# A change to a kernel

A Trainium2 kernel in raw Bass. Each change is traced through the code before it is run; then its result is given, and at the end why.

## The inputs

From the reference program:

~~~python
D_MODEL = 1024
BATCH = 1
SEQ = 512
DEPTH = 1
GRID_W = 64
CTX_LEN = 256
F_GROUPS = 4
F_GROUP_DIM = 128
F_WIDTH = F_GROUPS * F_GROUP_DIM
DN_HEADS = 8
DN_HEAD_DIM = 128
DN_WIDTH = DN_HEADS * DN_HEAD_DIM
DN_CHUNK = 64
SHORT_CONV = 5
N_DIR = 2
N_BRANCH = 2
COL_A = 0
COL_B = COL_A + N_DIR * DN_HEADS
COL_K = COL_B + N_DIR * DN_HEADS
COL_V = COL_K + DN_WIDTH
COL_Q = COL_V + DN_WIDTH
COL_Z = COL_Q + DN_WIDTH
COL_F = COL_Z + DN_WIDTH
COL_G = COL_F + F_WIDTH
IN_COLS = COL_G + N_BRANCH * D_MODEL
PEER_HEADS = 8
PEER_N_KEYS = 128
PEER_EXPERTS = PEER_N_KEYS * PEER_N_KEYS
PEER_KEY_DIM = 256
PEER_TOPK = 16
PEER_TOKEN_BLOCK = 128
N_MOD = 6
DEEPNORM_ALPHA = (2 * DEPTH) ** 0.25
DEEPNORM_BETA = (8 * DEPTH) ** -0.25
LN_EPS = 1e-6
RMS_EPS = 1e-6
L2_EPS = 1e-6
kernel_name = "hybrid_fnet_deltanet_peer_dit_layer"
_drawn_inputs = setup_inputs
def setup_inputs(seed: int = 0) -> dict:
    key = jax.random.key(seed)
    ks = jax.random.split(key, 20)
    def nrm(k, shape, s):
        return jax.random.normal(k, shape, jnp.float32) * s
    dir_shape = (DEPTH, N_DIR, DN_HEADS)
    dt = jnp.exp(jax.random.uniform(ks[9], dir_shape, jnp.float32, math.log(1e-3), math.log(1e-1)))
    return {
        'x': nrm(ks[0], (BATCH, SEQ, D_MODEL), 1.0),
        'c': nrm(ks[1], (BATCH, D_MODEL), 1.0),
        'ctx': nrm(ks[2], (BATCH, CTX_LEN, D_MODEL), 1.0),
        'c_ctx': nrm(ks[3], (D_MODEL,), 1.0),
        'w_ada': nrm(ks[4], (DEPTH, D_MODEL, N_MOD * D_MODEL), 0.5 * D_MODEL ** -0.5),
        'b_ada': nrm(ks[5], (DEPTH, N_MOD * D_MODEL), 0.02),
        'w_in': nrm(ks[6], (DEPTH, D_MODEL, IN_COLS), D_MODEL ** -0.5),
        'conv_w': nrm(ks[7], (DEPTH, SHORT_CONV, 3 * DN_WIDTH), SHORT_CONV ** -0.5),
        'a_log': jnp.log(jax.random.uniform(ks[8], dir_shape, jnp.float32, 1.0, 16.0)),
        'dt_bias': dt + jnp.log(-jnp.expm1(-dt)),
        'dn_norm_w': 1.0 + nrm(ks[10], (DEPTH, DN_HEAD_DIM), 0.02),
        'w_four': nrm(ks[11], (DEPTH, F_WIDTH, D_MODEL), F_WIDTH ** -0.5),
        'w_dn': nrm(ks[12], (DEPTH, DN_WIDTH, D_MODEL), DN_WIDTH ** -0.5),
        'w_out': nrm(ks[13], (DEPTH, D_MODEL, D_MODEL), DEEPNORM_BETA * D_MODEL ** -0.5),
        'ln_g': 1.0 + nrm(ks[14], (DEPTH, 2, D_MODEL), 0.02),
        'ln_b': nrm(ks[15], (DEPTH, 2, D_MODEL), 0.02),
        'peer_w_query': nrm(ks[16], (DEPTH, D_MODEL, PEER_HEADS * PEER_KEY_DIM), D_MODEL ** -0.5),
        'peer_sub_keys': nrm(ks[17], (DEPTH, PEER_HEADS, 2, PEER_N_KEYS, PEER_KEY_DIM // 2),
                             (PEER_KEY_DIM // 2) ** -0.5),
        'peer_u': nrm(ks[18], (DEPTH, PEER_EXPERTS, D_MODEL), D_MODEL ** -0.5),
        'peer_v': nrm(ks[19], (DEPTH, PEER_EXPERTS, D_MODEL), DEEPNORM_BETA * PEER_HEADS ** -0.5),
    }
def setup_inputs(seed=0):
    import zlib
    import numpy as np
    out = dict(_drawn_inputs(seed))
    spreads = {}
    factors = {'ctx': 8.0,
     'c_ctx': 8.0,
     'b_ada': 6.666,
     'a_log': 5.816,
     'dt_bias': 3.064,
     'dn_norm_w': 8.0}
    for name, (base, spread) in spreads.items():
        noise = np.random.default_rng([zlib.crc32(name.encode()), seed]).standard_normal(out[name].shape)
        drawn = base * np.exp(spread * noise) if base else spread * noise
        out[name] = __import__('jax').numpy.asarray(drawn.astype(out[name].dtype))
    for name, factor in factors.items():
        out[name] = (out[name] * factor).astype(out[name].dtype)
    return out
~~~

## The kernel

This version passes the check below. Parts that the changes do not touch are left out, as marked.

~~~python
import math
from contextlib import ExitStack
import numpy as np
import concourse.bass as bass
from concourse import mybir
F32 = mybir.dt.float32
F32R = mybir.dt.float32r
U32 = mybir.dt.uint32
ACT = mybir.ActivationFunctionType
ALU = mybir.AluOpType
AX = mybir.AxisListType
P = 128
D = 1024
KB = D // P
SEQ, CTX, GRID_W = 512, 256, 64
LAT = SEQ // P
CT = CTX // P
NCH = CT + LAT
H = 8
# ... lines 20 to 23 left out
LEVELS = 7
HB = P // 2
FG = 4
# ... lines 27 to 29 left out
RMS_EPS = 1e-6
L2_EPS = 1e-6
FAR = -1.0e30
GTOK = 64
# ... lines 34 to 39 stand in the diff
G_STORE = (0, 2, 4, 5)
GL_PARTS, GQ_PARTS = 2, 3
FACTOR_PARTS = GL_PARTS + GQ_PARTS
T_HEAD = 0
T_F = T_HEAD + 4 * H
T_FOUR = T_F + FG
# ... lines 46 to 53 left out
DT = SEQ - P
# ... lines 55 to 71 left out
RING = 4
# ... lines 73 to 78 left out
C_U = C_ID + P
C_NEG = C_U + 2 * P
C_LVL = C_NEG + 2 * P
C_IDH = C_LVL + LEVELS * HB
# ... lines 83 to 89 stand in the diff
    c = np.zeros((P, C_ALL), np.float32)
    r = np.arange(P)
    c[:, C_ID:C_ID + P] = np.eye(P)
    j, i = r[:, None], r[None, :]
# ... lines 94 to 97 left out
    for lv in range(LEVELS):
# ... lines 99 to 101 left out
        near = -1.0 * (low | low.T) if lv < LEVELS - 1 else np.full((P, P), -1.0)
        c[0:HB, C_LVL + lv * HB:C_LVL + (lv + 1) * HB] = near[0:HB, 0:HB]
        c[HB:P, C_LVL + lv * HB:C_LVL + (lv + 1) * HB] = near[HB:P, HB:P]
    c[:, C_IDH:C_IDH + HB] = r[:, None] % HB == np.arange(HB)
    c[:, C_ONE:C_ONE + P] = 1.0
# ... lines 107 to 118 stand in the diff
    return ap.unsqueeze(len(shape)).to_broadcast([*shape, n])
def rep(ap, n):
    shape = [int(s) for s in ap.shape]
    return ap.unsqueeze(1).to_broadcast([shape[0], n, *shape[1:]])
class Map:
    def __init__(self, nc, at, end):
        self.nc, self.at, self.end = nc, at, end
    def branch(self):
        return Map(self.nc, self.at, self.end)
    def facing(self, other):
        self.at += (other.at - self.at) % LINE
        return self
    def __call__(self, name, shape, dt=F32):
        t = self.nc.alloc_sbuf_tensor_at(name, [P, *shape], dt, offset=self.at)
        self.at += (4 * int(np.prod(shape)) + 31) // 32 * 32
        assert self.at <= self.end, (name, self.at, self.end)
        return t
def layer_kernel(nc, A):
    stack = ExitStack()
    with stack:
        def sem(name):
            return stack.enter_context(nc.semaphore(name))
        def sems(name, n):
            return [sem(f"{name}{i}") for i in range(n)]
        bank = [stack.enter_context(nc.psum_tensor(f"bank{i}", [P, 512], F32)) for i in range(2)]
        pair = stack.enter_context(nc.psum_tensor("pair", [P, D], F32))
        bank += [pair[:, 0:512], pair[:, 512:1024]]
        bank += [stack.enter_context(nc.psum_tensor(f"bank{i}", [P, 512], F32)) for i in range(4, 8)]
        buf = Map(nc, (nc.sbuf_base + 31) // 32 * 32, nc.sbuf_usable_end)
        spent = buf.branch()
        spent.at += 4 * C_U
        cst = buf("cst", [C_ALL])
        raw = buf("raw", [2, KB * P])
        weights = buf.branch()
        w_hi = buf("w_hi", [RING, KB * P], F32R)
        row_first = buf.branch()("row_first", [ADA_FIRST * P])
        w_lo = buf("w_lo", [RING, KB * P], F32R)
        spare = buf.branch()
        hole_i = buf.branch()("hole_i", [KB, SEQ])
        lat_hi = buf("lat_hi", [KB, SEQ], F32R)
        hole_j = buf.branch()("hole_j", [KB, SEQ])
        ada_c = buf.branch()("ada_c", [4, KB * P])
# ... lines 161 to 175 left out
        def u_dir(d):
            return cst[:, C_U + d * P:C_U + (d + 1) * P]
        def neg_dir(d):
            return cst[:, C_NEG + d * P:C_NEG + (d + 1) * P]
        after = buf.branch()
        dn = buf("dn", [H, SEQ])
        buf.facing(weights)
        fou = buf.branch()
# ... lines 184 to 195 left out
        inp = buf.branch()
# ... lines 197 to 209 left out
        cv = buf("cv", [2, SEQ])
        kT = buf("kT", [NCH * P])
        qT = buf("qT", [SEQ])
        vT = buf("vT", [NCH * P])
        kk_diag = buf("kk_diag", [NCH, P])
        sqq = buf("sqq", [SEQ])
        Kn = buf("Kn", [NCH, P])
        kS = buf("kS", [NCH * P])
        Vt = buf("Vt", [NCH, P])
# ... lines 219 to 228 stand in the diff
        St = buf("St", [NDIR, 2, P])
        row = buf("row", [ADA_W])
        fT = buf.branch()("fT", [FG, SEQ])
        dY = buf("dY", [NU, P])
        Lt = buf("Lt", [NCH, P])
        sqo_t = buf("sqo_t", [SEQ])
# ... lines 235 to 241 left out
        rno = buf("rno", [LAT])
        fy_hi = ctx_hi[:, :, :].rearrange("p a b -> p (a b)").rearrange("p (a b) -> p a b", a=FG)
        fy_lo = ctx_lo[:, :, :].rearrange("p a b -> p (a b)").rearrange("p (a b) -> p a b", a=FG)
        fou.at += 4 * 2 * KB * CTX
# ... lines 246 to 253 stand in the diff
        ma = low("ma", [3, SEQ])
        assert low.at <= mer.at - 4 * KB * SEQ
        dn_hi = mer("dn_hi", [H, SEQ], F32R)
        dn_lo = mer("dn_lo", [H, SEQ], F32R)
        mg_hi = mer("mg_hi", [KB, SEQ], F32R)
        mg_lo = mer("mg_lo", [KB, SEQ], F32R)
        raw_more = after.branch()("raw_more", [2, KB * P])
        after.at += 4 * 2 * KB * P
        x1_late = after("x1_late", [2, D])
        pst = after.branch()
# ... lines 264 to 268 left out
        pst_end = pst.at
# ... lines 270 to 275 left out
        assert spent.at <= nc.sbuf_base + 4 * C_ONE
        eidT = after("eidT", [3, DT])
        gu = after("gu", [4, DT])
        keys = after.branch()
        found = keys.branch()
        sk = keys("sk", [2 * PH, P])
        qq = keys("qq", [RING, SEQ])
# ... lines 283 to 288 left out
        keys.at = max(keys.at, found.at)
# ... lines 290 to 300 left out
        g_dram = nc.dram_tensor("g_dram", (DT // GTOK, P, PK, GTOK), F32, kind="Internal").ap()
        x1_dram = nc.dram_tensor("x1_dram", (LAT, P, D), F32, kind="Internal").ap()
        gu_dram = nc.dram_tensor("gu_dram", (PK, P, DT), F32, kind="Internal").ap()
        top = buf.branch()
        top.at = (nc.sbuf_usable_end - 4 * (ROWS + 1) * D) // 32 * 32
# ... lines 306 to 331 left out
        mods_done = sem("mods_done")
# ... lines 333 to 370 left out
        xt_done = sem("xt_done")
# ... lines 372 to 384 left out
        sq_sum = sem("sq_sum")
# ... lines 386 to 390 left out
        out_done = sem("out_done")
        gc_st = sem("gc_st")
        dy_ld = sem("dy_ld")
        qts_ld = sem("qts_ld")
        ld_late, ld_gb = sem("ld_late"), sem("ld_gb")
        x1_out = sem("x1_out")
# ... lines 397 to 403 stand in the diff
        mer_mm = sem("mer_mm")
        sig = sem("sig")
        mer_v = sem("mer_v")
# ... lines 407 to 478 left out
        def flat3(t):
            return t.rearrange("p a b -> p (a b)")
        K_LAT, K_CTX, V_LAT, V_CTX, Q_LAT, Z_LAT = range(6)
        P_BANK = (2, 0, 7, 0, 1, 7)
        P_SLOT = (0, 0, 1, 1, 2, 3)
# ... lines 484 to 489 stand in the diff
            nc.tensor.matmul(out, hi, rl, start=False, stop=False)
            return nc.tensor.matmul(out, lo, rh, start=False, stop=stop)
        def w_block(slot, k):
            c = slice(k * P, (k + 1) * P)
            return w_hi[:, slot, c], w_lo[:, slot, c]
        block = stack.enter_context(nc.Block())
        @block.sync
        def _(sp_):
            def load_w(n, slot):
                sp_.dma_start(raw_at(slot), A["w"][n]).then_inc(raw_full[slot], 16)
            def load_ada(m, slot):
                sp_.dma_start(ada[:, slot, :], A["w_ada"][m]).then_inc(ada_full[slot], 16)
            sp_.dma_start(cond[:, :, :], A["cond"]).then_inc(ld_cond, 16)
            sp_.dma_start(b_ada[:, :], A["b_ada"]).then_inc(ld_cond, 16)
            for t in range(NCH):
                src = A["ctx"][t * P:(t + 1) * P, :] if t < CT else A["x"][(t - CT) * P:(t - CT + 1) * P, :]
                sp_.dma_start(xin[:, t, :], src).then_inc(ld_x[t], 16)
                sp_.dma_start(first_ada(t), A["w_ada"][t]).then_inc(ada_in[t // 4], 16)
                if t == 3:
                    sp_.dma_start(cst[:, :], A["cst"]).then_inc(ld_cst, 16)
            sp_.dma_start(ab_w[:, :, :], A["ab_w"]).then_inc(ld_ab, 16)
            sp_.dma_start(dtb[:, :], A["dtb"].partition_broadcast(P)).then_inc(ld_ab, 16)
            sp_.dma_start(alog[:, :], A["alog"].partition_broadcast(P)).then_inc(ld_ab, 16)
            for m in range(NCH, 12):
                sp_.dma_start(first_ada(m), A["w_ada"][m]).then_inc(ada_in[m // 4], 16)
            for m in range(12, ADA_FIRST):
                sp_.dma_start(first_ada(m), A["w_ada"][m]).then_inc(gu_st[m - 12], 16)
            sp_.dma_start(cw[:, :, :], A["cw"]).then_inc(ld_head, 16)
            sp_.dma_start(nrm_w[:, :], A["nrm_w"]).then_inc(ld_head, 16)
# ... lines 519 to 529 left out
            def load_decay_rows(h):
                sp_.dma_start(flat3(dY[:, :, :]), gc_dram[h].partition_broadcast(P)).then_inc(dy_ld, 16)
# ... lines 532 to 569 left out
            sp_.wait_ge(part_lo, FG + H)
# ... lines 571 to 591 left out
            def load_gl(q, slot, part):
                n = V_LOAD // GL_PARTS
                own = slice(part * n, (part + 1) * n)
                src = gu_dram.rearrange("(q i) p t -> q p i t", i=V_LOAD)
                sp_.dma_start(gl[slot][:, own, :], src[q, :, own, :]).then_inc(v_full[slot], 16)
            def load_gq(q, slot, part):
                n = DT // GTOK // GQ_PARTS
                own = slice(part * n, (part + 1) * n)
                src = g_dram.rearrange("g j (q i) t -> q j g (i t)", i=V_LOAD)
                sp_.dma_start(gq[slot][:, own, :, :].rearrange("p g i t -> p g (i t)"),
                              src[q, :, own, :]).then_inc(v_full[slot], 16)
# ... lines 603 to 645 left out
            for b in range(LAT):
# ... lines 647 to 650 left out
                sp_.dma_start(A["out"][b * P:(b + 1) * P, :], xo[:, b, :]).then_inc(st_out, 16)
            sp_.wait_ge(st_out, LAT * 16)
        @block.scalar
        def _(act):
            def hi(n, i, m, slot):
                act.wait_ge(raw_full[slot % 2], (i * m[0] + m[1]) * 16)
                nc.scalar.copy(w_hi[:, slot, :], raw[:, slot % 2, :]).then_inc(hi_done, 1)
# ... lines 658 to 660 left out
            def first_row(c):
                act.wait_ge(ada_mm, 4 * c + 4)
                nc.scalar.copy(row_first[:, c * ADA_W:(c + 1) * ADA_W], bank[3 + c][:, :]).then_inc(row_done, 1)
# ... lines 664 to 666 left out
            nc.scalar.copy(ab_hi[:, :, :], ab_w[:, :, :]).then_inc(ab_split, 1)
            nc.scalar.activation(expa[:, :], alog[:, :], ACT.Exp).then_inc(gate_act, 1)
            first_row(2)
            for k in range(KB):
                act.wait_ge(mods_done, 1 if k < KB // 2 else 2)
# ... lines 672 to 677 left out
                nc.scalar.copy(lat_hi[:, k, :], hm[:, k % 2, CTX:]).then_inc(hin_hi, 1)
                act.wait_ge(hin_lo, ctx_mod(k))
                nc.scalar.copy(ctx_hi[:, k, :], hm[:, k % 2, 0:CTX]).then_inc(hin_hi, 1)
# ... lines 681 to 688 left out
            nc.scalar.copy(abT[0:32, CTX:], bank[4][0:32, :]).then_inc(ab_split, 1)
            nc.scalar.copy(abT[0:32, 0:CTX], bank[5][0:32, 0:CTX]).then_inc(ab_split, 1)
# ... lines 691 to 701 left out
            def silu_of(n, o):
                dst, a, b = ((kT, CTX, CTX + SEQ), (kT, 0, CTX), (vT, CTX, CTX + SEQ), (vT, 0, CTX), (qT, 0, SEQ))[o]
                act.wait_ge(conv, n * 5 + (o + 1))
                nc.scalar.activation(dst[:, a:b], cv[:, o % 2, 0:b - a], ACT.Silu).then_inc(silu, 1)
            def next_hi(n, j):
                hi(None, n, (2, 3 + j // 2), j)
            def square_q(n):
                act.wait_ge(sq_sum, n)
                act.wait_ge(silu, n * 5 + 5)
                nc.scalar.activation(sqq[:, :], qT[:, :], ACT.Square, scale=math.sqrt(RMS_EPS * P)).then_inc(sq_done, 1)
# ... lines 712 to 715 left out
            def identity_x(n):
                act.wait_ge(mx_mm, n * 14)
                nc.scalar.copy(Xh[:, :, :, :].rearrange("p d c n -> p (d c) n"), rep(ident_h, NU)).then_inc(id_done, 1)
            def identity_xt(n):
                act.wait_ge(xtt_mm, n * 12)
                act.wait_ge(xt_done, n * 18)
                nc.scalar.copy(XTh[:, :, :, :].rearrange("p d c n -> p (d c) n"), rep(ident_h, NU)).then_inc(id_done, 1)
# ... lines 723 to 725 left out
            def diagonal_xt(h):
                act.wait_ge(solve, h * 12)
                act.wait_ge(xt_done, h * 18 + 12)
                for z in range(2):
                    nc.scalar.copy(XT[half(z), :, :, half(z)].rearrange("p d c n -> p (d c) n"),
                                   XTh[half(z), :, :, :].rearrange("p d c n -> p (d c) n")).then_inc(xt_done, 1)
            def silu_z(n):
                act.wait_ge(proj, n * 6 + 6)
                nc.scalar.activation(flat3(dn[:, bass.ds(n, 1), :]), bank[P_BANK[Z_LAT]][:, :], ACT.Silu).then_inc(z_done, 1)
            def keys_lat(n):
                act.wait_ge(turned, n * 4 + 2)
                act.wait_ge(kd_done, n * 3)
                nc.scalar.copy(flat3(Kn[:, CT:NCH, :]), bank[0][:, :]).then_inc(kev, 1)
            def keys_ctx(n):
                act.wait_ge(turned, n * 4 + 4)
                nc.scalar.copy(flat3(Kn[:, 0:CT, :]), bank[6][:, 0:CTX]).then_inc(kev, 1)
# ... lines 742 to 749 left out
            def square_o(h):
                act.wait_ge(o_done, h + 1)
                act.wait_ge(ssqo, h)
                nc.scalar.activation(sqo_t[:, :], bank[2][:, :], ACT.Square, scale=1.0 / math.sqrt(P)).then_inc(sqo, 1)
            def ada_row(h):
                act.wait_ge(ada_mm, h * 4 + (ADA_FIRST + 4))
                nc.scalar.copy(row[:, :], bank[5][:, :]).then_inc(row_done, 1)
            def inverse(h, fin):
                for lv in range(1, LEVELS - 1):
                    for g in range(2):
                        act.wait_ge(xt_done, h * 18 + (2 * (lv - 1) + g + 1))
# ... lines 761 to 809 left out
            nc.scalar.copy(gT[0:H * NU, :], bank[6][0:H * NU, 0:P]).then_inc(gate_act, 1)
# ... lines 811 to 833 left out
                inverse(h, True)
                next_head(h)
            inverse(H - 1, True)
            def hi_n(q, i=0, per=0):
# ... lines 838 to 843 stand in the diff
                if m == 1:
                    ada_row(H - 1)
                act.wait_ge(f_mm, m + 1)
                nc.scalar.copy(fT[:, m, :], bank[F_BANK[m % 2]][:, :]).then_inc(f_ev, 1)
# ... lines 848 to 859 stand in the diff
                act.wait_ge(f_mm, FG + m + 1)
                nc.scalar.copy(fourT[:, m, :], bank[m % 2][:, :]).then_inc(f_ev, 1)
                if m % 2:
                    hi_n(T_FOUR + RING + m // 2)
            act.wait_ge(part_lo, FG + H)
            x_rows = A["x"].rearrange("(b p) n -> p b n", p=P)
            act.dma_start(x1_late[:, :, :], x_rows[:, 2:4, :]).then_inc(ld_late, 16)
            for i in range(2):
                act.wait_ge(g2_mm, i + 1)
                nc.scalar.copy(g1row[:, i * 512:(i + 1) * 512], bank[6 + i][:, :]).then_inc(g2_ev, 1)
            with act.Fori(0, 2) as i:
                for m in range(4):
                    for t in range(2):
# ... lines 873 to 875 left out
                        hi_n(T_MERGE + RING + 3 * m + t, i, 12)
                    act.wait_ge(mer_v, i * 12 + (3 * m + 3))
                    nc.scalar.copy(mg_hi[:, bass.ds(i * 4 + m, 1), :], ma[:, 2:3, :]).then_inc(mgh, 1)
                    hi_n(T_MERGE + RING + 3 * m + 2, i, 12)
            act.wait_ge(mgl, KB)
            act.dma_start(gb[:, 0, :], A["ln"][0].partition_broadcast(P)).then_inc(ld_gb, 16)
            act.dma_start(gb[:, 1, :], A["ln"][2].partition_broadcast(P)).then_inc(ld_gb, 16)
            for i in range(2):
                act.wait_ge(g2_mm, 2 + i + 1)
                nc.scalar.copy(g2row[:, i * 512:(i + 1) * 512], bank[6 + i][:, :]).then_inc(g2_ev, 1)
            for m in range(2 * KB - 2):
                act.wait_ge(out_mm, m + 1)
                if m == 0:
                    act.dma_start(x1_early[:, :, :], x_rows[:, 0:2, :]).then_inc(ld_late, 16)
                hi_n(T_OUT + RING + m)
            def modulate(dst, src, k):
                nc.scalar.activation(dst, src, ACT.Identity, bias=mods[:, 3 * KB + k, 0:1],
                                     scale=mods[:, 4 * KB + k, 0:1]).then_inc(hin_mod, 1)
            for g in range(KB // 2):
# ... lines 895 to 898 left out
                nc.scalar.copy(lat_hi[:, 2 * g:2 * g + 2, 0:2 * P], h2[:, 2 * g:2 * g + 2, :]).then_inc(hin_hi, 1)
# ... lines 900 to 911 left out
            act.wait_ge(part_lo, FG + H + KB // 2)
            act.wait_ge(h2_tok, KB)
            act.dma_start(sk[:, :, :], A["sub_keys"]).then_inc(ld_late, 16)
# ... lines 915 to 922 left out
            with act.Fori(0, 2) as i:
                for j in range(PH):
                    act.wait_ge(q_mm, i * PH + (j + 1))
                    nc.scalar.copy(qq[:, j % RING, :], bank[j % 2][:, :]).then_inc(q_ev, 1)
# ... lines 927 to 932 left out
                    nc.scalar.copy(sc[:, j % 2, :, :].rearrange("p a b -> p (a b)"), bank[4 + j % 2][:, :]).then_inc(s_ev, 1)
# ... lines 934 to 941 left out
            nc.scalar.copy(bank[5][:, 0:P], iota).then_inc(e_free, 1)
# ... lines 943 to 954 left out
            def gate_block(i, j, first):
                act.wait_ge(gs_st[j], i * (16 * G_PARTS))
                for w in range(GTOK // 8):
# ... lines 958 to 967 left out
                    nc.scalar.copy(w_hi[:, n % RING, :], raw_at(raw_slot(n))).then_inc(hi_done, 1)
# ... lines 969 to 975 left out
            def act_c(i, y):
                act.wait_ge(cf_done, i + (y + 1))
                nc.scalar.copy(c_hi[:, y % 4, :], cf[:, y % 2, :]).then_inc(ch, 1)
            for x in range(X_END, PK):
# ... lines 980 to 982 left out
                if x == PK - 4:
                    act.dma_start(gb2[:, 0, :], A["ln"][1].partition_broadcast(P)).then_inc(ld_gb, 16)
                    act.dma_start(gb2[:, 1, :], A["ln"][3].partition_broadcast(P)).then_inc(ld_gb, 16)
# ... lines 986 to 1013 left out
        def _(pool):
# ... lines 1015 to 1041 left out
            def add_squares(f):
                pool.wait_ge(sqo, f + 1)
                pool.wait_ge(sq_done, f + 1)
                nc.gpsimd.tensor_add(sqo_t[:, :], sqo_t[:, :], sqq[:, :]).then_inc(sq_sum, 1)
            def inverse(h, fin):
# ... lines 1047 to 1049 left out
                pool.wait_ge(xt_done, h * 18 + 2)
# ... lines 1051 to 1088 left out
            def early_low(g):
                pool.wait_ge(hin_hi, 2 * KB + g + 1)
                nc.gpsimd.tensor_sub(lat_lo[:, 2 * g:2 * g + 2, 0:2 * P], h2[:, 2 * g:2 * g + 2, :],
                                     lat_hi[:, 2 * g:2 * g + 2, 0:2 * P].bitcast(F32)).then_inc(part_lo, 1)
# ... lines 1093 to 1154 left out
        def _(dve):
# ... lines 1156 to 1175 left out
            def scales(a, b):
                return nc.vector.scalar_tensor_tensor(
                    mods[:, a:b, :], bank[7][:, 2 * a:2 * b].rearrange("p (a b) -> p a b", b=2), 1.0,
                    bc(b_ada[:, a:b], 2), ALU.add, ALU.add).then_inc(mods_done, 1)
            def modulate_ctx(k):
                dve.wait_ge(mods_done, 1 if k < KB // 2 else 2)
# ... lines 1182 to 1240 left out
            def conv_of(h, o):
                kind, lat = P_KIND[o], o in (K_LAT, V_LAT, Q_LAT)
                n_row, row = (SEQ // GRID_W, GRID_W) if lat else (1, CTX)
                src = bank[P_BANK[o]][:, 0:n_row * row].rearrange("p (r n) -> p r n", r=n_row)
                dst = cv[:, o % 2, 0:n_row * row].rearrange("p (r n) -> p r n", r=n_row)
# ... lines 1246 to 1298 left out
            def first_masked(n, g):
                dve.wait_ge(lt, (n + 1) * (NG + NCH))
                for z in range(2):
                    nc.vector.tensor_tensor(W[half(z), 3 * g:3 * g + 3, :], Lt[half(z), 3 * g:3 * g + 3, half(z)],
                                            rep(cst[half(z), C_LVL:C_LVL + HB], 3), ALU.mult).then_inc(mask_t, 1)
            def first_transposed(n, g):
# ... lines 1305 to 1307 left out
                nc.vector.tensor_tensor(xt_v, xt_v, as_pairs(flat3(W[:, 3 * g:3 * g + 3, :]), 0), ALU.add).then_inc(xt_done, 1)
# ... lines 1309 to 1320 left out
            def output_norms(f, src):
                dve.wait_ge(ssqo, f + 1)
                nc.vector.tensor_scalar(ro[:, :], src, L2_EPS * RMS_EPS * P, None, ALU.add).then_inc(ro_done, 1)
            def gate_output(f):
# ... lines 1325 to 1327 left out
                nc.vector.scalar_tensor_tensor(o_h, bank[2][:, :], nrm_w[:, 0:1], o_h, ALU.mult, ALU.mult).then_inc(out_done, 1)
            def scale_output(f):
                dve.wait_ge(rbc_mm, f + 1)
                dve.wait_ge(out_done, f * 2 + 1)
                o_h = flat3(dn[:, bass.ds(f, 1), :])
                nc.vector.tensor_tensor(o_h, o_h, bank[1][:, :], ALU.mult).then_inc(out_done, 1)
            def modulation(h):
                dve.wait_ge(row_tr, h + 3)
                nc.vector.tensor_tensor(mods[:, bass.ds(h * 4 + ADA_FIRST, 4), :],
                                        bank[6][:, 0:8].rearrange("p (a b) -> p a b", b=2),
                                        bc(b_ada[:, bass.ds(h * 4 + ADA_FIRST, 4)], 2), ALU.add).then_inc(mods_done, 1)
            def inverse(h, fin):
# ... lines 1340 to 1342 left out
                for lv in range(1, LEVELS):
# ... lines 1344 to 1359 left out
                    for g in range(2):
# ... lines 1361 to 1366 left out
                        if lv < LEVELS - 1:
                            xt_v = pairs(XTh, lv, 3 * g, 3)
                            nc.vector.tensor_tensor(xt_v, xt_v, as_pairs(new, lv), ALU.add).then_inc(xt_done, 1)
                            continue
                        nc.vector.tensor_copy(XT[half(0), 1, 3 * g:3 * g + 3, half(1)],
                                              new[half(0), :].rearrange(b4, b=HB)).then_inc(xt_done, 1)
                        nc.vector.tensor_copy(XT[half(1), 0, 3 * g:3 * g + 3, half(0)],
                                              new[half(1), :].rearrange(b4, b=HB)).then_inc(xt_done, 1)
# ... lines 1375 to 1389 left out
            def new_state(h, s, d):
                dve.wait_ge(kdv, h * 10 + (2 * s + d + 1))
                if s == 0:
                    nc.vector.tensor_copy(St[:, d, 0, :], bank[3 + d][:, 0:P]).then_inc(state, 1)
                else:
                    dve.wait_ge(state, h * 10 + (2 * (s - 1) + d + 1))
# ... lines 1396 to 1401 stand in the diff
                    conv_on = more and 1 <= s <= 4
                    tap = conv_of(n, s - 1) if conv_on else None
                    if s:
                        for d in range(NDIR):
                            residual(h, s, d)
                    if more:
# ... lines 1408 to 1419 left out
                    if more:
# ... lines 1421 to 1436 left out
                    if s == 0:
                        if more:
                            decay(n, range(8, NU))
                        if fin:
# ... lines 1441 to 1446 stand in the diff
                            tap(3)
                        if s == 3:
                            decay_sums(n)
# ... lines 1450 to 1483 left out
                inverse(h, True)
                scan(h, True, True)
            inverse(H - 1, True)
# ... lines 1487 to 1505 stand in the diff
            dve.wait_ge(mods_done, H + 2)
# ... lines 1507 to 1513 stand in the diff
                    nc.vector.tensor_tensor(ma[:, 0, :], sg[:, 0, :], fourT[:, bass.ds(i * 4 + m, 1), :].rearrange("p o n -> p (o n)"),
                                            ALU.mult).then_inc(mer_v, 1)
                    dve.wait_ge(sig, i * 8 + (2 * m + 2))
# ... lines 1517 to 1524 left out
            def norm(dst, src, after_, n_after, gains):
                done = NCH + 2 * LAT
                for t in range(LAT):
                    dve.wait_ge(after_, n_after(t))
                    for i in range(2):
                        nc.vector.bn_stats(stats[:, t, i, :], src[:, t, i * 512:(i + 1) * 512]).then_inc(ln_stat, 1)
# ... lines 1531 to 1536 left out
                for t in range(LAT):
                    nc.vector.tensor_scalar(dst[:, t, :], src[:, t, :], mv[:, t, 0:1], rstd[:, t:t + 1],
                                            ALU.subtract, ALU.mult).then_inc(ln_out, 1)
                n_gain = 2 * LAT
                for t in range(LAT):
                    dve.wait_ge(ln_out, NCH + LAT + t + 1)
                    nc.vector.tensor_tensor(dst[:, t, :], dst[:, t, :], gains[:, 0, :], ALU.mult).then_inc(ln_gain, 1)
                for t in range(LAT):
                    dve.wait_ge(ln_gain, n_gain + t + 1)
                    nc.vector.tensor_tensor(dst[:, t, :], dst[:, t, :], gains[:, 1, :], ALU.add).then_inc(ln_bias, 1)
# ... lines 1547 to 1559 left out
            def moments(t, src, after_):
                for i in range(2):
                    dve.wait_ge(after_, 2 * t + i + 1)
                    nc.vector.bn_stats(stats[:, t, i, :], src[i]).then_inc(ln_stat, 1)
# ... lines 1564 to 1594 left out
            dve.wait_ge(ld_late, 48)
# ... lines 1596 to 1621 left out
            def top16(src, cut, vals, ids, n, wait, count):
                turn(count)
                for i in range(n):
                    nc.vector.max(vals[i][:, 0:8], src[i]).then_inc(count, 1)
                wait(n + 1)
                turn(count)
                for i in range(n):
                    nc.vector.max_index(ids[i][:, 0:8], vals[i][:, 0:8], src[i]).then_inc(count, 1)
                    nc.vector.match_replace(cut[i], vals[i][:, 0:8], src[i], -3.0e38).then_inc(count, 1)
# ... lines 1631 to 1851 left out
        def _(pe):
            mm, transpose = nc.tensor.matmul, nc.tensor.transpose
# ... lines 1854 to 1872 left out
            def turn_in(k):
# ... lines 1874 to 1876 left out
                for t in range(NCH):
                    dst = bank[2 + k % 2][:, t * P:(t + 1) * P] if t < CT else bank[k % 2][:, (t - CT) * P:(t - CT + 1) * P]
# ... lines 1879 to 1933 left out
            def key_products(n, chunks):
                pe.wait_ge(silu, n * 5 + 2)
                pe.wait_ge(mods_done, n + 2)
                for c in chunks:
                    kc = kT[:, c * P:(c + 1) * P]
                    dst = bank[5][:, (c - CT) * P:(c - CT + 1) * P] if c >= CT else bank[6][:, c * P:(c + 1) * P]
# ... lines 1940 to 1964 left out
            def inverse(h, fin):
                for lv in range(1, LEVELS):
# ... lines 1967 to 1976 left out
                    if lv == 2 and fin:
                        pe.wait_ge(sq_sum, h)
# ... lines 1979 to 1994 left out
                    for g in range(2):
# ... lines 1996 to 2003 left out
                        else:
                            pe.wait_ge(xt_done, h * 18 + (2 * (lv - 1) + g + 1))
# ... lines 2006 to 2024 left out
            def scan(h, fin, fill):
                first = True
                for s in range(NCH):
# ... lines 2028 to 2030 left out
                    if s == CT:
# ... lines 2032 to 2034 left out
                        else:
                            pe.wait_ge(out_done, h * 2 - 1)
# ... lines 2037 to 2049 left out
                    for d in range(NDIR):
# ... lines 2051 to 2053 left out
                        elif d == 0:
                            pe.wait_ge(xt_done, h * 18 + 18)
                        rhs = Rd[:, d, :] if s else Vt[:, c, :]
                        mm(bank[3 + d][:, 0:P], XT[:, 1 - d, c, :], rhs, start=True, stop=True).then_inc(solve, 1)
# ... lines 2058 to 2104 left out
            def fourier_fill(h):
# ... lines 2106 to 2108 left out
                def fill(s, slot):
                    i = 3 * s + slot
                    if (s, slot) == (0, 0):
                        pe.wait_ge(xt_done, h * 18 + 18)
                    if (s, slot) == (4, 0):
                        pe.wait_ge(row_done, h + (ADA_FIRST * P // ADA_W + 1))
                    for m, k in blocks[ends[i] - counts[i]:ends[i]]:
                        if k == 0:
                            pe.wait_ge(split_done, T_F + m + 1)
                            if m >= 2:
                                pe.wait_ge(f_ev, m - 1)
                        last = mm3(bank[F_BANK[m % 2]][:, :], *w_block(m, k), lat_hi[:, k, :], lat_lo[:, k, :], k == 0,
# ... lines 2121 to 2138 left out
            for d in range(NDIR):
                v = gall[:, :].rearrange("p (a d c) -> p d a c", d=NDIR, c=2)[:, d]
                o = bank[5][:, 0:H * NU].rearrange("p (a d c) -> p d a c", d=NDIR, c=2)[:, d]
                mm(o, u_dir(d), v, start=True, stop=True).then_inc(gate_mm, 1)
            mm(bank[5][:, H * NU:2 * H * NU], ones, gall[:, :], start=True, stop=True).then_inc(gate_mm, 1)
# ... lines 2144 to 2156 left out
            inverse(0, False)
            scan(0, False, next_head(0, False))
            for h in range(1, H - 1):
                inverse(h, True)
# ... lines 2161 to 2200 stand in the diff
            def spread_row(i):
                pe.wait_ge(diag_done, i + 1)
                pe.wait_ge(g2_ev, 2 * i)
# ... lines 2204 to 2210 stand in the diff
                    for t in range(3):
                        n = 3 * m + t
                        pe.wait_ge(split_done, i * 12 + (T_MERGE + n + 1))
                        if 4 * i + m >= 2:
# ... lines 2215 to 2220 left out
            def out_block(t, k, slot):
                c = slice(t * P, (t + 1) * P)
                for lhs, rhs in ((mg_hi, w_hi), (mg_lo, w_hi), (mg_hi, w_lo)):
                    for i in range(2):
                        last = mm(bank[2 * t + i][:, :], lhs[:, k, c], rhs[:, slot, i * 512:(i + 1) * 512],
# ... lines 2226 to 2303 left out
            pe.wait_ge(part_lo, FG + H + KB // 2)
            for i in range(2):
                for j in range(PH):
# ... lines 2307 to 2322 left out
                    if j == 0:
                        pe.wait_ge(ld_late, 64)
# ... lines 2325 to 2381 left out
def lay_out(x, c, ctx, c_ctx, w_ada, b_ada, w_in, conv_w, a_log, dt_bias, dn_norm_w, w_four, w_dn,
# ... lines 2383 to 2388 left out
        return np.ascontiguousarray(t, dtype=f).reshape(-1, P, KB * P)
# ... lines 2390 to 2403 left out
    cst, dft = constants()
# ... lines 2405 to 2436 left out
~~~

## The check

Each version is built for the chip and then run in the instruction-level simulator with its race detector on. The run must end, and the outputs must be finite and agree with the reference within bounds. A version can fail by a data race, a semaphore race, a deadlock, NaN or inf, wrong values, a read of memory that it has not written, or a refusal by the build. The simulator fills memory that was never written with NaN and refuses most reads of bytes that still belong to an earlier tile. The race detector takes semaphore waits and drains, with what follows from them, as order. Queue order serves between TensorE's matmuls and transposes, except in the row-tile case below; on another engine it does not order a compute instruction's write after an earlier compute instruction's read, whatever the distance. It also counts as data races, when nothing orders them, two engines on one PSUM bank and 32-partition quadrant, reads included; two matmuls from different row tiles of one tiling mode into one bank and quadrant; and two Pool instructions in which different Q7 cores both read or both write the same 16 partitions, the cores being counted from each operand's start partition. A wait on an engine's compute instruction covers its earlier compute instructions. Most reads of SBUF or PSUM bytes last written under another tensor's name are refused, padding included.

## Change 1, to the kernel above

~~~diff
--- before.py
+++ after.py
@@ -34,6 +34,7 @@
 TK_N = 24
 CD_N, CD_EXP = 56, 48
 V_LOAD = 8
+RADIX = SEQ // P
 LINE = 512
 N_IT = PK // (2 * V_LOAD) - 1
 G_PARTS = 4
@@ -83,7 +84,7 @@
 C_ONE = C_IDH + P
 C_IOTA = C_ONE + P
 C_DFT = C_IOTA + P
-C_SEL = C_DFT + 2 * P
+C_SEL = C_DFT + 3 * P
 C_ALL = C_SEL + 2
 ADA_G = 4
 def constants():
@@ -107,12 +108,12 @@
     c[:, C_IOTA:C_IOTA + P] = r[None, :]
     a = 2 * np.pi * ((j * i) % P) / P
     c[:, C_DFT:C_DFT + P] = np.cos(a) / math.sqrt(P)
-    c[:, C_DFT + P:C_SEL] = np.sin(a) / math.sqrt(P)
+    c[:, C_DFT + P:C_DFT + 2 * P] = np.sin(a) / math.sqrt(P)
+    c[:, C_DFT + 2 * P:C_SEL] = c[:, C_DFT:C_DFT + P]
     c[:, C_SEL:] = r[:, None] % (P // ADA_G) == np.arange(2)
-    t = np.arange(SEQ)
-    b = 2 * np.pi * ((t[:, None] * t[None, :]) % SEQ) / SEQ
-    dft = np.stack([np.cos(b) / math.sqrt(SEQ), -np.sin(b) / math.sqrt(SEQ)])
-    dft = dft.reshape(2, LAT, P, SEQ).transpose(2, 0, 1, 3).astype(np.float32)
+    near, out = np.arange(P), np.arange(RADIX)[:, None] + RADIX * np.arange(P)[None, :]
+    b = 2 * np.pi * ((near[:, None, None] * out[None]) % SEQ) / SEQ
+    dft = np.stack([np.cos(b) / math.sqrt(SEQ), -np.sin(b) / math.sqrt(SEQ)], axis=1).astype(np.float32)
     return c, np.ascontiguousarray(dft)
 def bc(ap, n):
     shape = [int(s) for s in ap.shape]
@@ -219,10 +220,12 @@
         Kd = buf("Kd", [NU, P])
         att = buf("att", [2, NDIR, 2 * P])
         XT = buf("XT", [NDIR, NCH, P])
+        solved = buf.branch()
         Xh = buf("Xh", [NDIR, NCH, HB])
         XTh = buf("XTh", [NDIR, NCH, HB])
         T = buf("T", [NCH, HB])
         W = buf("W", [NCH, HB])
+        qTs_at = buf.at
         qTs = buf("qTs", [2, NDIR, 2 * P])
         Rd = buf("Rd", [NDIR, P])
         Vn = buf("Vn", [NDIR, P])
@@ -246,8 +249,10 @@
         fourT = fou("fourT", [KB, SEQ])
         mer = fou.branch().facing(weights)
         fou.at += 4 * FG * SEQ
-        fab = fou("fab", [FG, LAT, 2 * P])
-        dft = fou("dft", [2, LAT, SEQ])
+        fab = fou("fab", [FG, RADIX, 2 * P])
+        odd = solved("odd", [FG, 2 * P])
+        dft = solved("dft", [2, RADIX, P])
+        assert solved.at <= qTs_at
         low = after.branch()
         low.at += 4 * H * SEQ
         sg = low("sg", [2, SEQ])
@@ -397,7 +402,7 @@
         f_mm = sem("f_mm")
         f_ev = sem("f_ev")
         fab_mm = sem("fab_mm")
-        fab_ev = sem("fab_ev")
+        four_v = sem("four_v")
         fy_mm = sem("fy_mm")
         part_hi = sem("part_hi")
         part_lo = sem("part_lo")
@@ -484,6 +489,8 @@
         P_KIND = (0, 0, 1, 1, 2)
         P_FREED = (0, 0, 0, 2, 2, 3)
         F_BANK = (0, 7)
+        def by_rest(positions):
+            return positions.rearrange("p (r s) -> p s r", s=RADIX)
         XTT_BANK = (0, 7)
         def mm3(out, hi, lo, rh, rl, start, stop):
             nc.tensor.matmul(out, hi, rh, start=start, stop=False)
@@ -838,6 +845,8 @@
                 depth = 2 if q < T_RAW else RAW
                 act.wait_ge(raw_full[raw_slot(q)], i * (per // depth * 16) + raw_loads(q) * 16)
                 nc.scalar.copy(w_hi[:, q % RING, :], raw_at(raw_slot(q))).then_inc(hi_done, 1)
+            act.wait_ge(xt_done, 18 * H)
+            act.dma_start(dft[:, :, :, :], A["dft"]).then_inc(ld_late, 16)
             act.wait_ge(att_done, 4 * H)
             act.wait_ge(mx_mm, 14 * H)
             for m in range(FG):
@@ -848,12 +857,16 @@
                 if m < 2:
                     hi_n(T_F + RING + m)
             square_o(H - 1)
-            act.dma_start(dft[:, :, :, :], A["dft"]).then_inc(ld_late, 16)
-            for m in range(2, FG):
-                hi_n(T_F + RING + m)
+            act.wait_ge(sq_sum, H)
+            for m in range(FG):
+                act.wait_ge(fab_mm, 2 * m + 2)
+                nc.scalar.copy(flat3(fab[:, FG - 1 - m, 0:2, :]), bank[4 + 2 * (m % 2)][:, :]).then_inc(f_ev, 1)
+                if m % 2:
+                    hi_n(T_F + RING + 2 + m // 2)
             for m in range(FG):
                 act.wait_ge(fy_mm, m + 1)
-                nc.scalar.copy(fy_hi[:, m, :], bank[F_BANK[m % 2]][:, :]).then_inc(part_hi, 1)
+                nc.scalar.copy(by_rest(fy_hi[:, m, :]),
+                               bank[F_BANK[m % 2]][:, :].rearrange("p (s r) -> p s r", s=RADIX)).then_inc(part_hi, 1)
             for m in range(H):
                 nc.scalar.copy(dn_hi[:, m, :], dn[:, m, :]).then_inc(part_hi, 1)
             for m in range(KB):
@@ -1396,6 +1409,14 @@
                     nc.vector.scalar_tensor_tensor(St[:, d, s % 2, :], St[:, d, (s - 1) % 2, :],
                                                    one(egl, h, unit(d, walk(d)[s])), bank[3 + d][:, 0:P],
                                                    ALU.mult, ALU.add).then_inc(state, 1)
+            def fold(m):
+                near, far = fT[:, m, 0:2 * P], fT[:, m, 2 * P:SEQ]
+                dve.wait_ge(f_ev, m + 1)
+                nc.vector.tensor_sub(odd[:, m, :], near, far).then_inc(four_v, 1)
+                nc.vector.tensor_add(near, near, far).then_inc(four_v, 1)
+                dve.wait_ge(four_v, 3 * m + 2)
+                nc.vector.tensor_add(fT[:, m, 2 * P:3 * P], fT[:, m, 0:P], fT[:, m, P:2 * P])
+                nc.vector.tensor_sub(fT[:, m, 3 * P:SEQ], fT[:, m, 0:P], fT[:, m, P:2 * P]).then_inc(four_v, 1)
             def scan(h, fin, more):
                 n = h + 1
                 for s in range(NCH):
@@ -1441,6 +1462,8 @@
                             scale_output(h - 1)
                     if s == (3 if more else 5):
                         modulation(h)
+                    if not more and s in (2, 3, 5):
+                        fold((2, 3, 5).index(s))
                     if more:
                         if s in (1, 2, 3):
                             tap(2)
@@ -1487,19 +1510,22 @@
             scan(H - 1, True, False)
             nc.vector.tensor_scalar(mods[:, 4 * KB:5 * KB, :], mods[:, 4 * KB:5 * KB, :], 1.0, None,
                                     ALU.add).then_inc(mods_done, 1)
+            fold(FG - 1)
             gate_output(H - 1)
-            for e in range(2 * FG):
-                if e == 1:
-                    dve.wait_ge(sq_sum, H)
-                if e == 4:
+            dve.wait_ge(sq_sum, H)
+            for m in range(FG):
+                if m == 2:
                     output_norms(H - 1, bank[1][:, 0:LAT])
-                dve.wait_ge(fab_mm, e + 1)
-                nc.vector.tensor_copy(flat3(fab[:, e // 2, 2 * (e % 2):2 * (e % 2) + 2, :]),
-                                      bank[3 + e % 4][:, :]).then_inc(fab_ev, 1)
+                back, src = FG - 1 - m, bank[3 + 2 * (m % 2)]
+                dve.wait_ge(fab_mm, 2 * m + 1)
+                nc.vector.tensor_sub(fab[:, back, 2, :], src[:, 0:2 * P], src[:, 2 * P:4 * P])
+                nc.vector.tensor_add(fab[:, back, 3, :], src[:, 0:2 * P], src[:, 2 * P:4 * P]).then_inc(four_v, 1)
             scale_output(H - 1)
             for m in range(FG):
                 dve.wait_ge(part_hi, m + 1)
-                nc.vector.tensor_sub(fy_lo[:, m, :], bank[F_BANK[m % 2]][:, :], fy_hi[:, m, :].bitcast(F32)).then_inc(part_lo, 1)
+                nc.vector.tensor_sub(by_rest(fy_lo[:, m, :]),
+                                     bank[F_BANK[m % 2]][:, :].rearrange("p (s r) -> p s r", s=RADIX),
+                                     by_rest(fy_hi[:, m, :].bitcast(F32))).then_inc(part_lo, 1)
             for m in range(H):
                 dve.wait_ge(part_hi, FG + m + 1)
                 nc.vector.tensor_sub(dn_lo[:, m, :], dn[:, m, :], dn_hi[:, m, :].bitcast(F32)).then_inc(part_lo, 1)
@@ -1507,7 +1533,7 @@
             for i in range(2):
                 nc.vector.tensor_tensor(diag[i].rearrange("p (b n) -> p b n", n=P), rep(ident, KB),
                                         bc(mods[:, (2 + 3 * i) * KB:(3 + 3 * i) * KB, 0], P), ALU.mult).then_inc(diag_done, 1)
-            dve.wait_ge(f_ev, FG + KB)
+            dve.wait_ge(f_ev, 2 * FG + KB)
             with dve.Fori(0, 2) as i:
                 for m in range(4):
                     dve.wait_ge(sig, i * 8 + (2 * m + 1))
@@ -2161,40 +2187,48 @@
                 scan(h, True, next_head(h, True))
             inverse(H - 1, True)
             scan(H - 1, True, fourier_fill(H - 1))
-            dft_c = cst[:, C_DFT:C_DFT + 2 * P]
-            for e in range(2 * FG):
-                if e == 4:
+            dft_c, dft_s = cst[:, C_DFT:C_DFT + 2 * P], cst[:, C_DFT + P:C_SEL]
+            for m in range(FG):
+                if m == 1:
+                    pe.wait_ge(mods_done, H + 2)
+                if m == 2:
                     pe.wait_ge(sq_sum, H)
                     square_sums(sqo_t, bank[1][:, 0:LAT]).then_inc(ssqo, 1)
-                pe.wait_ge(f_ev, e // 2 + 1)
-                if e >= 4:
-                    pe.wait_ge(fab_ev, e - 3)
-                if e == 3:
-                    pe.wait_ge(mods_done, H + 2)
+                if m >= 2:
+                    pe.wait_ge(four_v, 3 * FG + m - 1)
+                    pe.wait_ge(f_ev, FG + m - 1)
+                dst = bank[3 + 2 * (m % 2)]
+                pe.wait_ge(four_v, 3 * m + 1)
+                mm(dst[:, 0:2 * P], odd[:, m, 0:P], dft_c, start=True, stop=True)
+                mm(dst[:, 2 * P:4 * P], odd[:, m, P:2 * P], dft_s, start=True, stop=True).then_inc(fab_mm, 1)
+                dst = bank[4 + 2 * (m % 2)]
+                pe.wait_ge(four_v, 3 * m + 3)
                 for b in range(2):
-                    t = 2 * (e % 2) + b
-                    last = mm(bank[3 + e % 4][:, b * 256:(b + 1) * 256], fT[:, e // 2, t * P:(t + 1) * P], dft_c,
-                              start=True, stop=True)
+                    last = mm(dst[:, b * 2 * P:(b + 1) * 2 * P], fT[:, m, (2 + b) * P:(3 + b) * P], dft_c, start=True,
+                              stop=True)
                 last.then_inc(fab_mm, 1)
             spread_norms(H - 1)
             pe.wait_ge(ld_late, 16)
             for m in range(FG):
-                pe.wait_ge(fab_ev, 2 * m + 2)
+                pe.wait_ge(four_v, 3 * FG + m + 1)
+                pe.wait_ge(f_ev, FG + m + 1)
                 if m >= 2:
                     pe.wait_ge(part_lo, m - 1)
-                for e in range(2):
-                    for t in range(LAT):
-                        last = mm(bank[F_BANK[m % 2]][:, :], fab[:, m, t, e * P:(e + 1) * P], dft[:, e, t, :],
-                                  start=e + t == 0, stop=e == 1 and t == LAT - 1)
+                for s, cos_at, sin_at in ((0, 0, 0), (1, 2, 3), (2, 1, 1), (3, 3, 2)):
+                    dst = bank[F_BANK[m % 2]][:, s * P:(s + 1) * P]
+                    mm(dst, fab[:, FG - 1 - m, cos_at, 0:P], dft[:, 0, s, :], start=True, stop=False)
+                    last = mm(dst, fab[:, FG - 1 - m, sin_at, P:2 * P], dft[:, 1, s, :], start=False, stop=True)
                 last.then_inc(fy_mm, 1)
-            pe.wait_ge(part_lo, FG)
-            pe.wait_ge(out_done, H * 2)
             for m in range(KB):
                 if m % 2 == 0:
                     pe.wait_ge(split_done, T_FOUR + m // 2 + 1)
+                if m == 1:
+                    pe.wait_ge(out_done, H * 2)
                 if m >= 2:
-                    pe.wait_ge(f_ev, FG + m - 1)
+                    pe.wait_ge(f_ev, 2 * FG + m - 1)
                 for k in range(FG):
+                    if m == 0:
+                        pe.wait_ge(part_lo, k + 1)
                     last = mm3(bank[m % 2][:, :], *w_block(m // 2, (m % 2) * FG + k), fy_hi[:, k, :], fy_lo[:, k, :],
                                k == 0, k == FG - 1)
                 last.then_inc(f_mm, 1)
@@ -2204,7 +2238,7 @@
                 for b in range(2):
                     mm(bank[6 + b][:, :], ones, diag[i][:, b * 512:(b + 1) * 512], start=True, stop=True).then_inc(g2_mm, 1)
             pe.wait_ge(part_lo, FG + H)
-            pe.wait_ge(f_ev, FG + KB)
+            pe.wait_ge(f_ev, 2 * FG + KB)
             spread_row(0)
             for i in range(2):
                 for m in range(4):
~~~

### Trace

1. The diff, hunk by hunk.
- Constants: `RADIX = 4`; `C_SEL` moves up by `P`; `cst` gains a third DFT block, a copy of the cosine; `dft` becomes [128, 2, 4, 128].
- Buffers: `odd` and `dft` move to `solved`, over `Xh`, `XTh`, `T` and part of `W`; `fab` stays in `fou`.
- Semaphore `fab_ev` goes, and `four_v` comes. `by_rest` gives a strided view.
- ACT: the `dft` DMA moves earlier. ACT copies half of `fab` from banks 4/6 on `f_ev`, and `fy_hi` is written strided.
- DVE: `fold(m)` runs inside the last scan and once after it. Half of `fab` comes from banks 3/5, and `fy_lo` is written strided. The `f_ev` totals rise by FG.
- PE: the channel DFT is split by banks 3/5 and 4/6, the position DFT is split into four column ranges, and the `part_lo` wait before the `fourT` products moves into the k loop.

2. Space. `Xh` and `XTh` take 3072 bytes each, `T` and `W` 1536 each, 9216 in all. `odd` takes 4·256·4 = 4096 and `dft` takes 2·4·128·4 = 4096, so 8192, and `assert solved.at <= qTs_at` holds. `cst` grows by 512 bytes. The total to the end of SBUF cannot be formed, and `fou` shrinks by 16 KiB.

3. Is the arithmetic right? With x0..x3 the four blocks of 128 positions, outputs s+4r need x0+x1+x2+x3 for s=0, its alternating sum for s=2, and a∓ib for s=1 and s=3, where a=x0−x2 and b=x1−x3. `odd` = [a, b]. After the in-place add the first half is [x0+x2, x1+x3], and the last two blocks hold the s=0 and s=2 sums. For s=1 the real part is (aC−bS)·cos − (aS+bC)·sin. `dft_s` is [sin, cos], so slot 2 is [aC−bS, aS−bC] and slot 3 is [aC+bS, aS+bC]. The tuple `(1, 2, 3)` takes the first half of slot 2 and the second half of slot 3, and `dft` holds −sin. Case s=3 uses the mirror tuple `(3, 3, 2)`. The `by_rest` position is 4r+s, as wanted. Values agree.

4. Layout of `dft`: `b` is [128, 4, 128], and stacking on axis 1 gives [128, 2, 4, 128], equal to the tile. All of its bytes are loaded before `pe.wait_ge(ld_late, 16)` passes.

5. Reuse under `solved`. ACT waits `xt_done` for 18H before the DMA, which covers the last level's XT copies by count. `fold(0)` waits `f_ev` 1, which ACT raises only after that wait, so the `odd` writes follow too. PE's exact last reads of `Xh`, `XTh`, `T` and `W` are in omitted lines. Nothing printed contradicts the order.

6. `fold(m)` by hand, m=0. DVE waits `f_ev` 1. Instruction A is `tensor_sub(odd[:, m, :], near, far)`, which reads `fT[:, 0, 0:512]` and raises `four_v` to 1. Instruction B is `tensor_add(near, near, far)`, which writes `fT[:, 0, 0:256]`. What orders B's write after A's read of the same bytes? The next wait, `dve.wait_ge(four_v, 3 * m + 2)`, stands after B. Between A and B there is neither a wait nor a drain. Under the check's rule, queue order on DVE does not put a write after an earlier read. The page "VectorE: DVE Perf Modes" in the Trainium skill also says the DRAIN is no data-visibility fence. A write-after-read race on `fT` is left open for m=0, and in the same form for m=1, 2 and 3.

7. The second half of `fold`: its write to `fT[:, m, 2P:3P]` follows the wait for 3m+2, which covers A and B as readers of `far`. The final sub writes 3P:4P and reads only the first half. Both are ordered. The total is three increments per m, so 12 after four folds.

8. Could `fold` inside the scan deadlock? `fold(0)` at s=2 needs `f_mm` 1, `att_done` 4H and `mx_mm` 14H. The filler `counts` and the `att_done` increments are omitted. PE's own filler for m=2 already waits `f_ev` 1 during this scan, and the one at s=4 waits `row_done`, behind `f_ev` 1 in ACT order. That makes the placement plausible, but the exact slots are not visible, so a cycle stays unproved.

9. Banks of the channel DFT. m=0 uses 3 and 4, and m=1 uses 5 and 6 after `mods_done` H+2. m=2 returns to 3 and 4 after `four_v` 13 (folds 12 plus one pair) and `f_ev` 5 (ACT's first fab copy). m=3 waits 14 and 6. ACT reads bank 4 after `fab_mm` 2 and DVE reads bank 3 after `fab_mm` 1, so the two engines never share a bank. These counts close.

10. Position DFT. Fab for m needs `four_v` 13+m and `f_ev` 5+m, matching its two producers. Four start=True groups in disjoint columns of one bank run one after another, and each is complete before the next clears the bits. m=0 goes to bank 0, m=1 to bank 7, m=2 to bank 0 after `part_lo` 1, and m=3 to bank 7 after `part_lo` 2.

11. What does PE write next? `fourT` m=0 goes to `bank[m % 2]` = bank 0. Its waits are `split_done` at T_FOUR+1 and, at k=0, `pe.wait_ge(part_lo, 0 + 1)`. Bank 0 still holds fy for m=2, read by ACT to raise `part_hi` 3 and by DVE to raise `part_lo` 3. Does `split_done` carry that order? That weight slot is T_F+4, converted by `hi_n(T_F + RING + 0)` in ACT's early fT loop, long before these reads. So the matmul may start once `part_lo` is 1, while ACT and DVE have yet to read bank 0. The removed `pe.wait_ge(part_lo, FG)` was what covered this. The wait at k=2 for `part_lo` 3 comes after the k=0 writes.

12. Is bank 1 covered? m=1 waits `out_done` 2H, after `scale_output(H - 1)` has read bank 1. The k loop of m=0 has already waited `part_lo` 4, so fy is complete for later m.

13. Remaining counts: ACT's four fab copies raise `f_ev` to 8, KB more make 16 = 2·FG+KB, as the later waits say. Fourier writes at m≥2 wait 2FG+m−1, which is right for bank m%2.

14. Weighing. Two unordered pairs are present. The `fold` pair lacks any wait in printed code on every schedule and is met first, during the last scan. The bank 0 overwrite of fy m=2 follows later, and could also give wrong values. The deadlock worry rests on unseen lines. The forecast is a data race, first on `fT` in `fold`.

Verdict before the run: it fails with a data race (chance of passing: 4 in 100).

### Result

The version was refused by the build.

~~~text
AssertionError: tensor_tensor: in0 and in1 cannot both be in PSUM; an instruction reads at most one non-scalar input from PSUM (copy one to SBUF first)
  line 2468, in kernel: layer_kernel(nc, aps)
  line 1167, in layer_kernel: @block.vector
  line 1521, in _: nc.vector.tensor_sub(fab[:, back, 2, :], src[:, 0:2 * P], src[:, 2 * P:4 * P])
~~~

## Trying a fix

The message says that `in0` and `in1` of one DVE instruction both lie in PSUM; its line 1521 is the first `fab` `tensor_sub`. `src` is `bank[3 + 2 * (m % 2)]`, and the change makes both halves of it operands; the `tensor_add` below has the same slip. No trace step found it. One half has to reach SBUF first. Slot 3 of `fab` can hold it without new space: copy, subtract into slot 2, add in place. The add overwrites what the subtraction reads, so each step needs its own `four_v` count, three per `m`, and both PE waits must follow. Two orders that steps 6 and 11 leave open are closed as well: a wait before the in-place add in `fold`, and `part_lo` 3 before `fourT` enters bank 0.

~~~diff
--- before.py
+++ after.py
@@ -1414,4 +1414,5 @@
                 dve.wait_ge(f_ev, m + 1)
                 nc.vector.tensor_sub(odd[:, m, :], near, far).then_inc(four_v, 1)
+                dve.wait_ge(four_v, 3 * m + 1)
                 nc.vector.tensor_add(near, near, far).then_inc(four_v, 1)
                 dve.wait_ge(four_v, 3 * m + 2)
@@ -1519,6 +1520,9 @@
                 back, src = FG - 1 - m, bank[3 + 2 * (m % 2)]
                 dve.wait_ge(fab_mm, 2 * m + 1)
-                nc.vector.tensor_sub(fab[:, back, 2, :], src[:, 0:2 * P], src[:, 2 * P:4 * P])
-                nc.vector.tensor_add(fab[:, back, 3, :], src[:, 0:2 * P], src[:, 2 * P:4 * P]).then_inc(four_v, 1)
+                nc.vector.tensor_copy(fab[:, back, 3, :], src[:, 2 * P:4 * P]).then_inc(four_v, 1)
+                dve.wait_ge(four_v, 3 * FG + 3 * m + 1)
+                nc.vector.tensor_sub(fab[:, back, 2, :], src[:, 0:2 * P], fab[:, back, 3, :]).then_inc(four_v, 1)
+                dve.wait_ge(four_v, 3 * FG + 3 * m + 2)
+                nc.vector.tensor_add(fab[:, back, 3, :], src[:, 0:2 * P], fab[:, back, 3, :]).then_inc(four_v, 1)
             scale_output(H - 1)
             for m in range(FG):
@@ -2196,5 +2200,5 @@
                     square_sums(sqo_t, bank[1][:, 0:LAT]).then_inc(ssqo, 1)
                 if m >= 2:
-                    pe.wait_ge(four_v, 3 * FG + m - 1)
+                    pe.wait_ge(four_v, 3 * FG + 3 * (m - 1))
                     pe.wait_ge(f_ev, FG + m - 1)
                 dst = bank[3 + 2 * (m % 2)]
@@ -2211,5 +2215,5 @@
             pe.wait_ge(ld_late, 16)
             for m in range(FG):
-                pe.wait_ge(four_v, 3 * FG + m + 1)
+                pe.wait_ge(four_v, 3 * FG + 3 * (m + 1))
                 pe.wait_ge(f_ev, FG + m + 1)
                 if m >= 2:
@@ -2229,5 +2233,5 @@
                 for k in range(FG):
                     if m == 0:
-                        pe.wait_ge(part_lo, k + 1)
+                        pe.wait_ge(part_lo, max(k, 2) + 1)
                     last = mm3(bank[m % 2][:, :], *w_block(m // 2, (m % 2) * FG + k), fy_hi[:, k, :], fy_lo[:, k, :],
                                k == 0, k == FG - 1)
~~~

Each DVE instruction now reads at most one PSUM tensor. The folds end at `four_v` 12 and the pairs at 15, 18, 21 and 24; PE waits 15 and 18 before reusing banks 3 and 5, then 15 to 24 before reading `fab`. `part_lo` 3 covers both readers of bank 0. No buffer grows. The remaining risk is in left-out lines: the last readers under `odd`, `dft` and `fab`, and a possible cycle through `fold` inside the scan. A pass is somewhat more likely than not. Chance of passing: 62 in 100.

The patched version passed the check.

The run confirms that the patched version builds and passes; it was not run on a chip. The patch cures the fault, in the `tensor_sub` and the `tensor_add` alike, and keeps the split DFT. It gives up the overlap of `fourT` m=0, k=0 and 1, with the reads of fy m=2, which was the hazard of step 11; the overlap with the reads of fy m=3 stays. No run shows that either of the added waits, in `fold` and on `part_lo`, is needed; by the check's rules both pairs lack an order without them. That nothing cyclic or still in use lay in left-out lines was a guess.

## Why change 1 failed

The deciding rule is that a VectorE instruction may take at most one non-scalar tensor input from PSUM. The PSUM page of the Trainium skill states it, and the builder enforces it; two slices of one bank are still two such inputs. Before the change a plain `tensor_copy`, with one input, took each bank of the channel DFT to `fab`, so the rule could not be broken there.

On a chip. The build refuses this version, so no program exists and nothing reaches a chip.

The trace in hindsight. Step 9 went wrong. It followed DVE's read of bank 3 through waits and bank sharing, ending "These counts close", without asking whether one instruction may read two PSUM tensors. The new line that binds `src` to a bank, and the two calls that pass it twice, showed it. Step 3 checked the same slots for arithmetic only.

Step 6 rested the forecast on `fold`, and step 14 and the verdict named a data race. The build refused the operands first, so this version never reached that pair in a run: by the check's rule its order is missing, and the patched version supplies it with `dve.wait_ge(four_v, 3 * m + 1)`.

Step 11's overwrite of bank 0 was not reached either. Its "once `part_lo` is 1" is off by one: PE has already waited for `part_lo` 2 before fy m=3. That still does not cover the reads of fy m=2, so its conclusion stands. The patched version waits for `part_lo` 3 at m=0, k=0, which follows both reads of fy m=2.

To carry over. When a change replaces a plain copy out of PSUM by a two-input VectorE instruction, trace each input to its allocation before counting semaphores: at most one non-scalar tensor input may lie in PSUM, even when both are slices of one bank.
